# A change to a kernel

A Trainium2 kernel in Tile. Each change is traced through the code before it is run; then its result is given, and at the end why.

## The inputs

From the reference program:

~~~python
D_MODEL = 2048
BATCH = 1
SEQ = 256
DEPTH = 1
GRID_W = 64
CTX_LEN = 256
EPS = 1e-6
A_WIDTH = D_MODEL // 2
A_HEAD = 64
A_HEADS = A_WIDTH // A_HEAD
A_DECAY_RANK = 64
A_ICLR_RANK = 64
A_LN_EPS = 64e-5
B_WIDTH = D_MODEL // 2
B_HEADS = 4
B_KEY = B_WIDTH // 2
B_DK = B_KEY // B_HEADS
B_DV = B_WIDTH // B_HEADS
B_GATE_RANK = 16
B_GATE_NORM = 16.0
B_CHUNK = 64
IN_SIZES = (3 * A_WIDTH, A_WIDTH, 2 * A_DECAY_RANK, 2 * A_ICLR_RANK,
            B_KEY, B_KEY, B_WIDTH, B_WIDTH, 2 * B_GATE_RANK, D_MODEL, D_MODEL)
P_IN = 3 * A_WIDTH + A_WIDTH + 2 * A_DECAY_RANK + 2 * A_ICLR_RANK + 2 * B_KEY + 2 * B_WIDTH + 2 * B_GATE_RANK + 2 * D_MODEL
kernel_name = "hybrid_rwkv7_gla_gated_dit_layer"
_first_inputs = setup_inputs
_narrow_inputs = setup_inputs
~~~

The reference program's inputs, by name, type and shape:

~~~text
x: float32 [1, 256, 2048]
c: float32 [1, 2048]
ctx: float32 [1, 256, 2048]
c_ctx: float32 [2048]
w_mod: float32 [1, 2048, 6144]
b_mod: float32 [1, 6144]
norm_g: float32 [1, 2048]
w_in: float32 [1, 2048, 11552]
conv_w: float32 [1, 3, 3, 3072]
a_w0: float32 [1, 2, 1024]
a_w2: float32 [1, 2, 64, 1024]
a_a0: float32 [1, 2, 1024]
a_a2: float32 [1, 2, 64, 1024]
a_k_k: float32 [1, 1024]
a_k_a: float32 [1, 1024]
a_r_k: float32 [1, 16, 64]
a_lnx_g: float32 [1, 1024]
a_lnx_b: float32 [1, 1024]
b_gk_w2: float32 [1, 2, 16, 512]
b_gk_b: float32 [1, 2, 512]
b_norm_g: float32 [1, 256]
w_a: float32 [1, 1024, 2048]
w_b: float32 [1, 1024, 2048]
w_out: float32 [1, 2048, 2048]
final_g: float32 [2048]
~~~

## The kernel

This version passes the check below. Parts that the changes do not touch are left out, as marked.

~~~python
from contextlib import ExitStack
import concourse.bass as bass
import concourse.tile as tile
from concourse import mybir
from concourse.masks import make_identity
F32 = mybir.dt.float32
F32R = mybir.dt.float32r
BF = mybir.dt.bfloat16
I32 = mybir.dt.int32
AF = mybir.ActivationFunctionType
OP = mybir.AluOpType
AX = mybir.AxisListType
PSUM = bass.MemoryType.PSUM
D = 2048
P = 128
# ... lines 16 to 57 left out
class Claim:
    def __init__(self, group, shape, name, *deps):
        self.group, self.shape, self.name, self.deps = group, shape, name, deps
class Issue:
# ... lines 62 to 66 left out
        self.at, self.rd, self.rings, self.free_at, self.tracks = {}, {}, {}, {}, []
# ... lines 68 to 150 left out
    def tile(self, pool, shape, dt, name, tag, bufs):
        r = self.rings.setdefault((pool.name, tag), [])
        x = pool.tile(shape, dt, name=name, tag=tag, bufs=bufs)
        if len(r) >= bufs:
            self.free_at[x.tensor.name] = self.rd.get(r[-bufs], 0.0)
        r.append(x.tensor.name)
        return x
# ... lines 158 to 170 left out
    def rel(self, x):
        nm = x.tensor.name
        b = self.bank_of.pop(nm)
        self.busy.discard(b)
        self.bank_free[b] = self.rd.get(nm, 0.0)
    def spawn(self, prio, gen, name=""):
        self.n += 1
        tr = [prio, self.n, gen, None, name, 0.0, None]
        self.tracks.append(tr)
        self.tracks.sort(key=lambda x: (x[0]() if callable(x[0]) else x[0], x[1]))
        self.step(tr, None)
    def step(self, tr, send):
# ... lines 183 to 194 left out
        elif isinstance(g, Claim):
            tr[6] = "pe"
            tr[5] = max((self.ready(x) for x in g.deps), default=0.0)
    def when(self, tr):
# ... lines 199 to 201 left out
        if isinstance(g, Claim):
# ... lines 203 to 205 left out
    def run(self, done):
        while not done():
# ... lines 208 to 238 left out
            elif isinstance(g, Claim):
# ... lines 240 to 243 left out
        self.__dict__.update(iss=iss, eng=eng, key=key, lazy=lazy)
# ... lines 245 to 256 left out
        self.iss, self.pool, self.name = iss, pool, pool.name
    def tile(self, shape, dt, name, tag=None, bufs=1):
        if tag is None:
            return self.pool.tile(shape, dt, name=name)
        return self.iss.tile(self.pool, shape, dt, name, tag, bufs)
# ... lines 262 to 266 left out
def hybrid_layer(tc, a, out):
    nc = tc.nc
    es = ExitStack()
    with es:
        es.enter_context(tc.manual_schedule())
        cp = es.enter_context(tc.tile_pool(name="const", bufs=1))
# ... lines 273 to 275 left out
        iss = Issue(ps, {"acc": (0, 1, 2, 3), "pa": (4, 5, 6, 7), "gg": (4, 5, 6, 7), "st": (2,), "u1": (3,), "py": (4,),
                         "g3": (5, 6, 7), "o2": (2, 3),
                         "f4": (0, 1, 2, 3, 4, 5, 6), "s1": (7,), "s2": (6, 7),
                         "xp": (0, 1, 2, 3, 4, 5, 6, 7)})
        rel = iss.rel
        engs = (nc.vector, "dve"), (nc.scalar, "act"), (nc.gpsimd, "pool"), (nc.tensor, "pe"), (nc.sync, "dma")
        V, S, G, T, Q = (Eng(iss, e, k, False) for e, k in engs)
        DV, AC, PO, PE, DM = (Eng(iss, e, k, True) for e, k in engs)
        w_in = a["w_in"][0]
        w_mod = a["w_mod"][0]
        CTX, LAT, ALL = slice(0, 256), slice(256, 512), slice(0, 512)
# ... lines 287 to 356 left out
        m_ab = cp.tile([P, 2, 2, 64], F32, name="m_ab")
        m_r = cp.tile([P, 2, 2, 64], F32, name="m_r")
# ... lines 359 to 381 left out
        def vec_block(k):
            st, n, c0 = vst[k]
            pt = yield Claim("gg", [P, P], "vpt", st)
            yield PE.transpose(pt[:, 0:n], st[0:n, :], ident[0:n, 0:n])
# ... lines 386 to 401 left out
        def const_track():
# ... lines 403 to 412 left out
            for hf in range(2):
                r = slice(64 * hf, 64 * hf + 64)
                o = -64.0 * hf
                lt, le, ge = (J, o, OP.is_gt), (J, o, OP.is_ge), (J, o, OP.is_le)
                rlt, rge = (K, 63.0 - o, OP.is_gt), (K, 63.0 - o, OP.is_le)
                for hd in range(2):
                    isb = hf == hd
                    for dst, d, (src, c, op) in ((m_ab, 0, lt), (m_ab, 1, lt if isb else rlt),
                                                (m_r, 0, le), (m_r, 1, rge if isb else ge)):
# ... lines 422 to 469 left out
        def load_all():
            while st["raws"] - oldest() < NRAW:
# ... lines 472 to 475 left out
                raw = iss.tile(wp, [P, nk, w], F32, "raw", "raw", NRAW)
                Q.dma_start(raw, jb.src[k0 * P:(k0 + nk) * P, c0:c0 + w].rearrange("(k p) c -> p k c", p=P))
                for hf in range(2):
                    halves.append([raw, jb, hf, k0 + hf * nk // 2, nk // 2, w, None, st["raws"], c0])
# ... lines 480 to 488 left out
        def splitter():
            yield lambda: ("mod", 0) in DONE
            while True:
# ... lines 492 to 495 left out
                raw, jb, hf, k0, nk, w = x[:6]
                r = raw[:, hf * nk:(hf + 1) * nk, :]
                H, L = (x[:, k0:k0 + nk, :] for x in jb.hold) if jb.hold else (None, None)
                H = iss.tile(wp, [P, nk, w], F32R, "wH", "wH", NSPLIT) if H is None else H
                yield AC.copy(H, r)
# ... lines 501 to 503 left out
        def stream():
            while True:
# ... lines 506 to 509 left out
                raw, jb, hf, k0, nk, w = x[:6]
# ... lines 511 to 527 left out
        def three(o, k, sw, H, L, xH, xL, first, last, **kw):
            if sw:
                return [PE.matmul(o, xH, H, start=first, stop=False, **kw), PE.matmul(o, xH, L, start=False, stop=False, **kw),
                        PE.matmul(o, xL, H, start=False, stop=last, **kw)]
            return [PE.matmul(o, H, xH, start=first, stop=False, **kw), PE.matmul(o, H, xL, start=False, stop=False, **kw),
                    PE.matmul(o, L, xH, start=False, stop=last, **kw)]
        def add_cm(src, c0, which, sl, prio, fn, take=None, skip=False, bank="acc"):
            n = sl.stop - sl.start
            def mm(ts, H, L, k0, nk, c0):
                rH, rL, o = (hH, hL, 0) if which == "h" else (lH, lL, 0) if "lat" in DONE else (hH, hL, 256)
                cl = slice(sl.start + o, sl.stop + o)
# ... lines 539 to 546 left out
            jobs.append(Job(src, [(k0, 8, c0, P) for k0 in range(0, KT, 8)], [Claim(bank, [P, n], "acc")], mm,
                            lambda ts: iss.spawn(prio, fn(ts[0]), "cm"), take=take, skip=skip))
        hready = [0]
        DONE = set()
        xT = sp.tile([P, KT, 512], F32, name="xT")
        def norm_track():
# ... lines 553 to 558 left out
            for q in range(4):
                for tt in range(4):
                    iss.spawn(2, flip_track(q, tt, rs), "flip")
        def flip_track(q, tt, rs):
            x = xts[tt][:, 512 * q:512 * q + 512]
            yield DV.tensor_scalar(x, x, rs[:, tt:tt + 1], None, op0=OP.mult)
            pt = yield Claim("xp", [P, 4, P], "xpt", x)
            yield [PE.transpose(pt[:, k, :], x[:, k * P:k * P + P], ident) for k in range(4)]
            yield (AC.copy if (q + tt) % 4 else DV.tensor_copy)(xT[:, 4 * q:4 * q + 4, tt * P:tt * P + P], pt)
            rel(pt)
            DONE.add(("x", q, tt))
        def mod_track():
            yield lambda: "cs" in DONE
            n = 0
            for k0, nk in KGROUPS:
                for b0 in (k0, 16 + k0):
                    bank = yield Claim("s1", [P, 2, 2 * P], "pg", wms[n])
                    pg = bank[:, 0]
                    for r in range(2 * nk):
                        wm = wms[n]
                        yield [PE.matmul(pg[32 * k:32 * k + 32, :], cs[:, 4 * r + k, :], wm[:, k, :],
# ... lines 580 to 582 left out
                    iss.spawn(0, mod_block(bank, b0, nk), "mod")
        def mod_block(bank, b0, nk):
            gv = sp.tile([P, nk * P], F32, name="gv", tag="gv", bufs=1)
            yield AC.copy(gv, bank[:, 0])
            pt = bank[:, 1].rearrange("p (j g m) -> p j g m", j=nk, g=4)
            yield [PE.transpose(pt[:, j].rearrange("p g m -> p (g m)"), gv[:, j * P:j * P + P], ident) for j in range(nk)]
# ... lines 589 to 591 left out
            yield DV.tensor_tensor(mv, mv, vv("b_mod", b0, nk)[:, :, None].to_broadcast([P, nk, 2]), op=OP.add)
            DONE.add(("mod", b0))
        def mod_cols(group, gv, w, b0, nk):
            pm = yield Claim(group, [P, nk, 2], "pm", gv)
            yield [PE.matmul(pm[:, j, :], gv[:, j * P:j * P + P], w, start=True, stop=True) for j in range(nk)]
            yield DV.tensor_tensor(modv[:, b0:b0 + nk, :], pm, vv("b_mod", b0, nk)[:, :, None].to_broadcast([P, nk, 2]),
# ... lines 598 to 600 left out
        def apply_track():
            for k0, nk in KGROUPS:
                yield lambda: ("mod", k0) in DONE and ("mod", 16 + k0) in DONE and all(("x", k0 // 4, t) in DONE for t in range(4))
                sc = sp.tile([P, 4, 2], F32, name="sc", tag="sc", bufs=2)[:, 0:nk, :]
                yield DV.scalar_tensor_tensor(sc, modv[:, 16 + k0:16 + k0 + nk, :], 1.0,
                                              vv("norm_g", k0, nk)[:, :, None].to_broadcast([P, nk, 2]),
                                              op0=OP.add, op1=OP.mult)
                for j in range(nk):
# ... lines 609 to 612 left out
                    yield AC.copy(hH[:, kt, :], xT[:, kt, :])
# ... lines 614 to 674 left out
        def gk_track(h, gp):
# ... lines 676 to 685 left out
            for d in range(2):
                pg = yield Claim("gg", [P, 512], "pgk", gl["lg"], w2s)
                yield PE.matmul(pg, w2s[:, d, :], gl["lg"], start=True, stop=True)
                b = vv("b_gk_b", 4 * d + h)
                yield AC.activation(ge[:, d, :], pg, AF.Abs, bias=b)
                yield DV.tensor_scalar(gm[:, d, :], pg, b, 0.0, op0=OP.add, op1=OP.min)
                rel(pg)
# ... lines 693 to 697 left out
        def gla_track(h, gp):
# ... lines 699 to 701 left out
            def parts(src, name):
                H, L = (gp.tile([P, 2, P], F32R, name=name + x, tag="kT" + x, bufs=1) for x in "HL")
                yield AC.copy(H, src)
                yield DV.tensor_sub(L, src, H)
                return H, L
            pa = yield Claim("pa", [P, 2, 2, 64], "pa")
            qds, Ss = [], []
            for d in range(2):
                gi = gm[:, d, :]
                cx = gp.tile([P, 257], F32, name="cx", tag="cx", bufs=1)
                if d == 0:
                    yield DV.memset(cx[:, 256:257], 0.0)
                    yield DV.tensor_tensor_scan(cx[:, 0:256][:, ::-1], gl["ones"], gi[:, CTX][:, ::-1], 0.0,
                                                op0=OP.mult, op1=OP.add)
                    cxs = cx[:, 1:257]
                else:
                    yield DV.memset(cx[:, 0:1], 0.0)
                    yield DV.tensor_tensor_scan(cx[:, 1:257], gl["ones"], gi[:, CTX], 0.0, op0=OP.mult, op1=OP.add)
# ... lines 720 to 723 left out
                gll = gi[:, LAT]
# ... lines 725 to 734 left out
                pk = yield Claim("gg", [P, 2, P], "pk", ks)
                yield [PE.transpose(pk[:, tt, :], ks[:, tt * P:tt * P + P], ident) for tt in range(2)]
# ... lines 737 to 747 left out
                pS = yield Claim("gg", [P, 256], "pS", kH, kL, vH, vL)
# ... lines 749 to 751 left out
                yield AC.copy(Sd[:, order[0], :], pS)
                rel(pS)
                b = []
                for c in range(4):
                    cs_ = slice(64 * c, 64 * c + 64)
                    pr = 64 * (c % 2)
                    b.append(PE.matmul(pa[pr:pr + 64, c // 2, d, :], ki[:, cs_], qd[:, cs_], start=True, stop=True))
                yield b
                pk = yield Claim("gg", [P, 2, P], "pk2", kl)
                yield [PE.transpose(pk[:, tt, :], kl[:, tt * P:tt * P + P], ident) for tt in range(2)]
                kH, kL = yield from parts(pk, "kl")
                rel(pk)
                for n in range(3):
                    c, c1 = order[n], order[n + 1]
                    pr = half(c % 2)
                    pS = yield Claim("gg", [P, 256], "pS2", kH, kL)
# ... lines 768 to 774 left out
            yield DV.tensor_tensor(am, pa, m_g[:, None, :, :].to_broadcast([P, 2, 2, 64]), op=OP.mult)
            rel(pa)
            at = am[:, :, 0, :]
            yield DV.tensor_tensor(at, am[:, :, 0, :], am[:, :, 1, :], op=OP.add)
            for par in range(2):
                pr = half(par)
                yield AC.copy(atH[pr, :, pr], at[pr])
                yield DV.tensor_sub(atL[pr, :, pr], at[pr], atH[pr, :, pr])
            ons = []
            for tt in range(2):
                po = yield Claim("gg", [P, 256], "po", atH, atL, *Ss)
                b = three(po, 0, True, vH[:, 2 + tt, :], vL[:, 2 + tt, :], atH[:, tt, :], atL[:, tt, :], True, False,
                          skip_group_check=True)
                for d in range(2):
                    for par in range(2):
                        c = 2 * tt + par
                        b.append(PE.matmul(po[half(par), :], qds[d][:, 64 * c:64 * c + 64], Ss[d][:, c, :], start=False, stop=d == 1,
                                           skip_group_check=True))
                yield b
                on = gp.tile([P, 256], F32, name="on", tag="on", bufs=2)
                sq = gp.tile([P, 1], F32, name="osq", tag="osq", bufs=2)
                yield AC.activation(on, po, AF.Square, accum_out=sq)
                yield DV.tensor_scalar(sq, sq, 1.0 / 256, 1e-6, op0=OP.mult, op1=OP.add)
                rs = yield from rsqrt(gp, sq, [P, 1], "ro")
                yield DV.tensor_scalar(on, po, rs, None, op0=OP.mult)
                rel(po)
                ons.append(on)
            DONE.add(("gla1", h))
            for j in range(2):
                yield lambda: ("b", 2 * h + j) in szs
                pT = yield Claim("gg", [P, 2, P], "pT", *ons)
                yield [PE.transpose(pT[:, tt, :], ons[tt][:, j * P:j * P + P], ident) for tt in range(2)]
                sz = szs.pop(("b", 2 * h + j))
                yield DV.scalar_tensor_tensor(sz, pT.rearrange("p a b -> p (a b)"), bnh[:, j:j + 1], sz,
                                              op0=OP.mult, op1=OP.mult)
                rel(pT)
                yield DM.dma_start(yb[:, 2 * h + j, :], sz)
                S_sz.n += 1
            DONE.add(("gla", h))
        def chunk(i, d):
            return i if d == 0 else (3 - i if i < 4 else 11 - i)
        def pieces(b, n):
            n = int(n)
            for i in range(0, len(b), n):
                yield b[i:i + n]
        def ch(ap):
            return ap.rearrange("p (c t) -> p c t", t=64)
        def half(hd):
            return slice(64 * hd, 64 * hd + 64)
        def rows(p):
            return half(p % 2), half(1 - p % 2)
# ... lines 826 to 832 stand in the diff
            wH = fp.tile([P, 2, 2, P], F32R, name="wh", tag="wh", bufs=1)
            yield PO.tensor_copy(wH, wl)
            wL = RW["wlo"]
            yield [PO.tensor_tensor(wL[half(d), :, d, :], wl[half(d), :, d, :], wH[half(d), :, d, :], op=OP.subtract)
                   for d in range(2)]
            def low_rank(o, i, d):
                return [PE.matmul(o, wH[:, i, d, :], low[:, i, d, :], start=True, stop=False),
                        PE.matmul(o, wL[:, i, d, :], low[:, i, d, :], start=False, stop=True)]
            kc = fp.tile([P, 512], F32, name="kc", tag="kc", bufs=1)
            Q.dma_start(kc, kv[p][0])
            ar = RW["ar"]
            sq = iss.tile(fp, [P, 512], F32, "sq", "t0", 2)
            yield AC.activation(sq, kc, AF.Square, scale=vv("a_k_k", p))
            pq = yield Claim("g3", [P, 512], "pq", sq)
            yield PE.matmul(pq, bo, sq, start=True, stop=True)
            rs = iss.tile(fp, [P, 512], F32, "rs", "t0", 2)
            yield [AC.activation(rs, pq, AF.Ln, bias=e12), AC.activation(rs, rs, AF.Exp, scale=-0.5)]
            rel(pq)
            kn = fp.tile([P, 512], F32, name="kn", tag="kn", bufs=1)
            yield DV.scalar_tensor_tensor(kn, kc, vv("a_k_k", p), rs, op0=OP.mult, op1=OP.mult)
            Dt = xp.tile([P, 8, 2], F32, name="Dt", tag="Dt", bufs=3)
            yield lambda: p == 0 or all((x, p - 1) in DONE for x in ("gg", "bt", "bv"))
            k0 = fp.tile([P, 256], F32, name="k0", tag="k0", bufs=1)
            bks, exps = [], []
            for d in range(2):
                dr = slice(64 * d, 64 * d + 64)
                pw = yield Claim("g3", [P, 512], "pw", wL, wH)
                yield low_rank(pw, 0, d)
                tw = iss.tile(fp, [P, 512], F32, "tw", "t0", 2)
                yield AC.activation(tw, pw, AF.Tanh, scale=0.5, bias=w0h[:, 8 * d + p:8 * d + p + 1])
                rel(pw)
                pal = yield Claim("g3", [P, 512], "pal", wL, wH)
                yield low_rank(pal, 1, d)
                yield DV.tensor_scalar(tw, tw, 1.0, None, op0=OP.add)
                C = iss.tile(fp, [P, 512], F32, "C", "C", 1)
                yield chunk_cumsum(C, tw, d == 1)
                ta = iss.tile(fp, [P, 512], F32, "ta", "t1", 2)
                yield AC.activation(ta, pal, AF.Tanh, scale=0.5, bias=a0h[:, 8 * d + p:8 * d + p + 1])
                rel(pal)
                eC = iss.tile(fp, [P, 8, 65], F32, "eC", "eC", 2)
                if d == 0:
                    yield DV.memset(eC[:, :, 0:1], 1.0)
                    inc, exc, end = eC[:, :, 1:65], eC[:, :, 0:64], eC[:, :, 64]
                else:
                    yield DV.memset(eC[:, :, 64:65], 1.0)
                    inc, exc, end = eC[:, :, 0:64], eC[:, :, 1:65], eC[:, :, 0]
                yield [AC.activation(inc, ch(C), AF.Exp, scale=-KDEC), AC.activation(C, C, AF.Exp, scale=KDEC)]
                t1 = iss.tile(fp, [P, 512], F32, "t1", "t2", 1)
                yield DV.scalar_tensor_tensor(t1, ta, 1.0, kn, op0=OP.add, op1=OP.mult)
                for g in range(2):
                    e4 = end[:, 4 * g:4 * g + 4]
                    yield DV.tensor_copy(Dt[:, 4 * g:4 * g + 4, d], e4 if d == 0 else e4[:, ::-1])
                bk = iss.tile(fp, [P, 8, 2, 64], F32, "bk", "bk", 2)
                yield AC.activation(ta, ta, AF.Identity, scale=kah[:, p:p + 1], bias=kai[:, p:p + 1])
                xb = p % 2
                bo_ = bk[:, :, xb, :] if d == 0 else bk[:, :, xb, ::-1]
                yield DV.scalar_tensor_tensor(bo_, ch(t1), -0.5, ch(C), op0=OP.mult, op1=OP.mult)
                kd = iss.tile(fp, [P, 512], F32, "kd", "t1", 2)
                yield DV.tensor_tensor(kd, kc, ta, op=OP.mult)
                yield DV.tensor_tensor(bk[:, :, 1 - xb, :], ch(kd), ch(C), op=OP.mult)
                if d == 0:
                    yield AC.copy(k0, kd[:, LAT])
                else:
                    yield DV.tensor_tensor(k0, k0, kd[:, LAT], op=OP.add)
                bks.append(bk)
                exps.append((inc, exc))
                iss.spawn(3, bt_track(p, d, bk), "bt")
            yield lambda: p == 0 or ("gg", p - 1) in DONE and ("aq", p - 1) in DONE
            kn8 = kn.rearrange("p (h i t) -> p i h t", h=2, t=64)
            for d in range(2):
                ao = ar[:, d, :, 0:2, :] if d == 0 else ar[:, d, ::-1, 0:2, ::-1]
                yield DV.tensor_tensor(ao, kn8, exps[d][1].rearrange("p (h i) t -> p i h t", h=2), op=OP.mult)
            yield lambda: p in rcs
            rc = rcs[p]
            for d in range(2):
                yield DV.tensor_tensor(ar[:, d, :, 2, :] if d == 0 else ar[:, d, ::-1, 2, :], ch(rc), exps[d][0][:, 4:8, :], op=OP.mult)
            RW.setdefault(p, {}).update(ar=ar, bks=bks, Dt=Dt)
            DONE.add(("feat", p))
            iss.spawn(4, bv_track(p, xp, rc, k0), "bv")
        def bv_track(p, xp, rc, rk):
            k0 = rk
            yield DV.scalar_tensor_tensor(rk, rc, vv("a_r_k", p), k0, op0=OP.mult, op1=OP.mult)
            S_rc.n += 1
            yield lambda: (p < 2 or ("post", p - 2) in DONE) and ("vc", p) in DONE
            vc = RW["vc", p]
            pb = yield Claim("g3", [P, 256], "pb", rk)
            yield PE.matmul(pb, bo, rk, start=True, stop=True)
            bv = xp.tile([P, 256], F32, name="bv", tag="bv", bufs=2)
            yield DV.tensor_tensor(bv, pb, vc[:, LAT], op=OP.mult)
            rel(pb)
            RW[p]["bv"] = bv
            DONE.add(("bv", p))
            DONE.add(("fe", p))
        def v_track(p, fp):
            yield lambda: p == 0 or ("vdone", p - 1) in DONE and ("bv", p - 1) in DONE
            vc = RW["vc", p] = fp.tile([P, 512], F32, name="vc", tag="vc", bufs=1)
            yield DM.dma_start(vc, kv[p][1])
            DONE.add(("vc", p))
        def past(p, i):
            return lambda: p < 2 or ("st", p - 2, i) in DONE
        def bt_track(p, d, bk):
            BK = RW["BK"][p % 2]
            for g in range(2):
                yield past(p, 4 * g + 3)
                pt = yield Claim("g3", [P, 4, P], "pbt", bk)
                yield [PE.transpose(pt[:, n, :], bk[:, 4 * g + n].rearrange("p a b -> p (a b)"), ident) for n in range(4)]
                o = BK[:, :, 4 * g:4 * g + 4, d, :].rearrange("p h i c -> p i h c")
# ... lines 940 to 974 stand in the diff
                for hd in range(2):
                    pg.append((yield Claim("g3", [P, 2, 2, 2, 64], f"pgl{hd}", *bks, ar)))
                yield [PE.matmul(pg[hd][:, ii, d], bks[d][half(hd), chunk(4 + i + ii, d)].rearrange("p a b -> p (a b)"),
                                 ar[half(hd), d, i + ii, 1:3, :], start=True, stop=True)
                       for ii in range(2) for d in range(2) for hd in range(2)]
# ... lines 980 to 1009 stand in the diff
            hq = int(4)
            for u in range(0, 16, hq):
                yield [PE.matmul(pH[q, u + x, :], RW["GMo"][q, u + x, :], RW["Lin"][q, u + x, :], start=True, stop=True,
                                 tile_position=(q.start, q.start)) for x in range(hq) for q in qs]
            yield AC.copy(GMo, pH[hs])
            rel(pH)
            W = RW["Lin"].rearrange("p a b -> p (a b)").rearrange("p (i u) -> p u i", u=32)
            yield DV.transpose(W[hs].rearrange("p u i -> p i u"), M)
            pZ = yield Claim("g3", [P, 16, 32], "pZ", GMo, Lin)
            for u in range(0, 16, hq):
                yield [PE.matmul(pZ[64 * hd:64 * hd + 32, u + x, :], RW["GMo"][qs[hd], u + x, :], W[qs[hd], 16 + u + x, :],
                                 start=True, stop=True, tile_position=(qs[hd].start, 64 * hd)) for x in range(hq) for hd in range(2)]
            yield lambda: p < 2 or ("sc1", p - 2) in DONE
            for hd in range(2):
                for blk in range(2):
                    r = slice(64 * hd + 32 * blk, 64 * hd + 32 * blk + 32)
                    yield (DV.tensor_copy if hd else AC.copy)(Z[r, :, 32 * blk:32 * blk + 32], W[qs[hd], 16 * blk:16 * blk + 16, :])
                yield (DV.tensor_copy if hd else AC.copy)(Z[64 * hd:64 * hd + 32, :, 32:64], pZ[64 * hd:64 * hd + 32])
            rel(pZ)
            s["Z"] = Z
            DONE.add(("gi", p))
        def aq_track(p, xp):
# ... lines 1032 to 1041 stand in the diff
            yield lambda: ("vc", p) in DONE
            UV, vc = RW["UV"], RW["vc", p]
            vs = rows(p)[1]
            for g in range(2):
                yield lambda: p == 0 or ("st", p - 1, 4 * g + 3) in DONE
                pV = yield Claim("g3", [P, 2, 2, 64], "pV", vc)
                yield [PE.transpose(pV[:, x].rearrange("p h v -> p (h v)"), vc[:, 256 * g + P * x:256 * g + P * x + P], ident)
                       for x in range(2)]
                for par in range(2):
                    i0, i1 = 4 * g + par, 4 * g + 3 - par
                    yield AC.copy(UV[vs, i0:i0 + 3:2, 0], pV[half(par)])
                    yield AC.copy(UV[vs, i1 - 2:i1 + 1:2, 1], pV[half(par), ::-1])
                rel(pV)
            DONE.add(("vdone", p))
            DONE.add(("mv", p))
        def sc_track(p, xp):
            yield lambda: all((x, p) in DONE for x in ("gi", "aq", "mv", "bt")) and (p == 0 or ("sc", p - 1) in DONE)
            s = RW[p]
            Dt, GM, GMr, BK, Z = (s[x] for x in ("Dt", "GM", "GMr", "BK", "Z"))
            UV, rq = RW["UV"], RW["rq"]
            us, vs = rows(p)
            DH = [(d, hd) for d in range(2) for hd in range(2)]
            pY = Sc = None
            for i in range(8):
                if i == 4:
                    pY = yield Claim("py", [P, 4, 64], "pY")
                    yield PE.matmul(pY.rearrange("p c v -> p (c v)"), zb[:, 0:P], zb, start=True, stop=False,
                                    skip_group_check=True)
                p1 = yield Claim("st", [P, 2, 64], "p1", *(UV[:, i, :, hd, :] for hd in range(2)))
                kr = slice(0, P) if i else vs
                b = [PE.matmul(p1[half(hd), d, :], GM[kr, hd, i, d, :], UV[kr, i, d, hd, :], start=True, stop=True)
                     for d, hd in DH]
                if i > 0:
                    SD = xp.tile([P, 2, 64], F32, name="SD", tag="SD", bufs=1)
                    b += [AC.activation(SD[:, d, :], Sc[:, d, :], AF.Copy, scale=Dt[:, i, d:d + 1]) for d in range(2)]
                yield b
                if i >= 4:
                    yield [PE.matmul(pY[half(hd), chunk(i, d) - 4, :], rq[us, d, i - 4, hd, :], UV[us, i, d, hd, :],
                                     start=False, stop=False, skip_group_check=True) for d, hd in DH]
                R = xp.tile([P, 2, 64], F32, name="R", tag="R", bufs=1)
                yield AC.copy(R, p1)
                rel(p1)
                pU = [None, None]
                for hd in range(2):
                    pU[hd] = yield Claim(("st", "u1")[hd], [P, 2, 64], f"pU{hd}", R)
                yield [PE.matmul(pU[hd][half(hd), d, :], Z[half(hd), 2 * i + d, :], R[half(hd), d, :], start=True, stop=True)
                       for d, hd in DH]
                yield [(DV.tensor_copy if hd else AC.copy)(UV[us, i, :, hd, :], pU[hd][half(hd)]) for hd in range(2)]
                rel(pU[0])
                rel(pU[1])
                pS = yield Claim("st", [P, 2, 64], "pSs", *(UV[:, i, :, hd, :] for hd in range(2)))
                yield [PE.matmul(pS[half(hd), d, :], BK[:, hd, i, d, :], UV[:, i, d, hd, :], start=True, stop=True)
                       for d, hd in DH]
                if i >= 4:
                    yield [PE.matmul(pY[half(hd), chunk(i, d) - 4, :], GMr[:, hd, i - 4, d, :], UV[:, i, d, hd, :],
                                     start=False, stop=i == 7, skip_group_check=True) for d, hd in DH]
                Sn = xp.tile([P, 2, 64], F32, name="Sn", tag="Sn", bufs=2)
# ... lines 1099 to 1106 left out
                if i < 7:
                    yield [(AC.copy if hd else DV.tensor_copy)(UV[us, i + 1, :, hd, :], Sn[half(hd)]) for hd in range(2)]
            DONE.add(("sc1", p))
            yield lambda: p == 0 or ("post", p - 1) in DONE
            mu = xp.tile([P, 4], F32, name="mu", tag="mu", bufs=2)
            yield DV.tensor_reduce(mu, pY, axis=AX.X, op=OP.add)
            yield DV.tensor_scalar(mu, mu, 1.0 / 64, None, op0=OP.mult)
            xc = xp.tile([P, 4, 64], F32, name="xc", tag="xc", bufs=1)
            yield DV.tensor_tensor(xc, pY, mu[:, :, None].to_broadcast([P, 4, 64]), op=OP.subtract)
            rel(pY)
            xq = xp.tile([P, 4, 64], F32, name="xq", tag="yt", bufs=1)
            DONE.add(("sc", p))
            yield AC.activation(xq, xc, AF.Square)
            var = xp.tile([P, 4], F32, name="var", tag="var", bufs=2)
            yield DV.tensor_reduce(var, xq, axis=AX.X, op=OP.add)
            yield DV.tensor_scalar(var, var, 1.0 / 64, 64e-5, op0=OP.mult, op1=OP.add)
            rl = yield from rsqrt(xp, var, [P, 4], "rl")
            yield DV.tensor_tensor(xc, xc, rl[:, :, None].to_broadcast([P, 4, 64]), op=OP.mult)
            yield lambda: ("a", p) in szs and ("fe", p) in DONE
            pt = yield Claim("g3", [P, 4, 64], "pyt", xc)
            yield [PE.matmul(pt[half(hd), c, :], xc[half(hd), c, :], ident[half(hd), half(hd)], start=True, stop=True)
                   for c in range(4) for hd in range(2)]
            sz = szs.pop(("a", p))
            yt = xp.tile([P, 256], F32, name="yt", tag="yt", bufs=1)
# ... lines 1131 to 1141 left out
        def y_split(i, k, n, y):
            H, L = mg["yH", i][:, k:k + n, :], mg["yL", i][:, k:k + n, :]
            yield AC.copy(H, y)
# ... lines 1145 to 1148 left out
        def first_mm(ts, H, L, k0, nk, c0):
            j0 = (c0 - C_K) // P
            for k in range(nk):
                kk = k0 + k
                for j in range(H.shape[2] // P):
                    cc = slice(P * j, P * j + P)
                    yield three(ts[j0 + j], kk, False, H[:, k, cc], L[:, k, cc], hH[:, kk, :], hL[:, kk, :],
                                kk == 0, kk == KT - 1)
        def first_done(ts):
            DONE.add("first")
            for j in (0, 1, 3, 4, 5, 6, 2):
                iss.spawn(20, kv_track(ts[j], j, 0), f"kv{j}")
        jobs.append(Job(w_in, [x for q in range(0, KT, 2) for x in
                               ((q, 2, C_K, 512), (q, 2, C_K + 512, P * NFIRST - 512))],
                        [Claim("f4", [P, 512], "acc") for _ in range(NFIRST)], first_mm, first_done,
# ... lines 1164 to 1170 left out
        def low_track(acc, i):
            yield lambda: "lg" in DONE and (i == 0 or ("low", 0) in DONE)
            t = pools["gla"].tile([P, 512], F32, name="lo", tag="ge", bufs=1)
            yield AC.activation(t, acc, AF.Tanh) if i == 0 else AC.copy(t, acc)
            rel(acc)
            for d in range(2):
                dr = slice(64 * d, 64 * d + 64)
                yield AC.copy(low[dr, i, d, :], t[dr])
# ... lines 1179 to 1182 left out
        def lg_track(gp):
            wg = gp.tile([P, 2, 512], F32, name="wg", tag="ge", bufs=1)[:, 0, :].rearrange("p (k c) -> p k c", c=32)
            yield DM.dma_start(wg, w_in[:, C_LG:C_LG + 32].rearrange("(k p) c -> p k c", p=P))
            pg = yield Claim("gg", [P, 512], "plg", wg)
            for k in range(0, KT, 4):
                for x in (hH, hL):
                    yield [PE.matmul(pg[32 * g:32 * g + 32, :], wg[:, k + g, :], x[:, k + g, :].bitcast(F32),
                                     start=k == 0 and x is hH, stop=k == KT - 4 and x is hL) for g in range(4)]
            lg = gp.tile([P, 512], F32, name="lg4", tag="ge", bufs=1)
            yield AC.copy(lg, pg)
            rel(pg)
# ... lines 1194 to 1196 left out
            pg = yield Claim("gg", [P, 512], "pls", lg, sel)
            yield PE.matmul(pg[0:96], sel.rearrange("p a b -> p (a b)"), lg, start=True, stop=True)
            yield AC.copy(gl["lg"], pg[0:96])
            yield DV.tensor_sub(gl["lg"][32:64], pg[32:64], gl["lg"][32:64])
            rel(pg)
            DONE.add("lg")
        def add_head(h):
            def qk(nm, n, h=h):
                def g(acc):
# ... lines 1206 to 1209 left out
                    else:
                        yield AC.copy(x, acc)
# ... lines 1212 to 1217 left out
            def mm(ts, H, L, k0, nk, c0):
                for kx in range(nk):
                    kk = k0 + kx
                    for tt in range(4):
                        tk = slice(tt * P, tt * P + P)
                        yield three(ts[tt // 2][:, tt % 2, :], kk, True, H[:, kx, :], L[:, kx, :], hH[:, kk, tk], hL[:, kk, tk],
                                    kk == 0 and tt % 2 == 0, kk == KT - 1, skip_group_check=True)
            def done(ts):
                def g():
                    yield lambda: h < 1 or ("gla1", h - 1) in DONE
                    vH, vL = (pools["gla"].tile([P, 4, 256], F32R, name=n, tag=n, bufs=1) for n in ("vH", "vL"))
                    for i in range(2):
                        yield AC.copy(vH[:, 2 * i:2 * i + 2, :], ts[i])
# ... lines 1231 to 1234 left out
                iss.spawn(5, g(), "v")
            jobs.append(Job(w_in, [(k0, 4, C_VB + 256 * h, 256) for k0 in range(0, KT, 4)],
                            [Claim("acc", [P, 2, 256], f"pv{i}") for i in range(2)], mm, done))
# ... lines 1238 to 1241 left out
        def gate_track():
# ... lines 1243 to 1248 left out
            for n in range(4):
                ga = pools["gla"].tile([P, 512], F32, name="ga", tag="ga", bufs=1)
                for k in range(KT):
                    if n < 3 or k < KT - 1:
                        yield load(KT * n + k + 1)
                    w, c = gw.pop(0), csl[:, k:k + 1].to_broadcast([P, 512])
# ... lines 1255 to 1259 left out
                yield from mod_cols("gg", ga, one2, 32 + 4 * n, 4)
# ... lines 1261 to 1290 left out
        def add_branch(i):
            for j in range(KT):
                def merge(acc, j=j):
# ... lines 1294 to 1299 left out
                    else:
# ... lines 1301 to 1305 left out
                        yield AC.copy(mg["mH"][:, j, :], mt)
# ... lines 1307 to 1313 left out
                jobs.append(Job(a[("w_a", "w_b")[i]][0], [(0, 8, P * j, P)], [Claim("acc", [P, 256], "acc")], mm,
                                lambda ts, merge=merge: iss.spawn(10, merge(ts[0]), "br"),
# ... lines 1316 to 1319 left out
        def add_out(n):
            c0, w = OUT[n]
            last = n == len(OUT) - 1
            def mm(ts, H, L, k0, nk, c0):
                for kx in range(nk):
                    kk = k0 + kx
                    yield lambda: ("br", 0, kk) in DONE
                    for i in range(1 if last else 2):
                        tk = slice(i * P, i * P + P)
                        yield three(ts[i], kk, True, H[:, kx, :], L[:, kx, :], mg["mH"][:, kk, tk], mg["mL"][:, kk, tk],
                                    kk == 0, kk == KT - 1)
                if last and k0 + nk == KT:
                    iss.spawn(8, out_track(n, 0, ts[0]), "out")
# ... lines 1333 to 1335 left out
            def done(ts):
                for i in range(1 if last else 0, 2):
                    iss.spawn(8, out_track(n, i, ts[i]), "out")
            nk = 1024 // w
            jobs.append(Job(a["w_out"][0], [(k0, nk, c0, w) for k0 in range(0, KT, nk)],
                            [Claim(("acc", "o2")[n % 2], [P, w], f"pout{i}") for i in range(2)], mm, done,
# ... lines 1342 to 1354 left out
            yield AC.activation(jk, yg, AF.Square, accum_out=mg["sq"][i][:, n:n + 1])
            yield PO.tensor_tensor(xs, yg, fg, op=OP.mult)
            DONE.add(("out", n, i))
        iss.spawn(0, cond_track(), "cond")
        iss.spawn(30, const_track(), "const")
        iss.spawn(1, mod_track(), "mods")
        iss.spawn(1, apply_track(), "apply")
        iss.spawn(0, norm_track(), "norm")
        iss.spawn(lambda: 9 if "b0" not in state or sum(1 for x in halves if x[6] is not None) >= 3 else 2.5,
                  splitter(), "split")
        iss.spawn(99, stream(), "dense")
        iss.run(lambda: hready[0] == KT and "const" in DONE)
        ses.close()
        lp = Pool(iss, es.enter_context(tc.tile_pool(name="hlat", bufs=1, reuse_waits="tile")))
        low = lp.tile([P, 2, 2, 512], F32R, name="low")
        lH = lp.tile([P, KT, 256], F32R, name="lH")
        lL = lp.tile([P, KT, 256], F32R, name="lL")
        for n in range(len(OUT)):
            add_out(n)
        pools["com"] = Pool(iss, es.enter_context(tc.tile_pool(name="com", bufs=1, reuse_waits="tile")))
        S_kv.n = 2
        ges = ExitStack()
        gp = pools["gla"] = Pool(iss, ges.enter_context(tc.tile_pool(name="gla", bufs=1, reuse_waits="tile")))
        def lat_track():
            yield lambda: ("mod", 36) in DONE
            for k in range(0, KT, 2):
                yield PO.tensor_copy(lH[:, k:k + 2, :], hH[:, k:k + 2, LAT])
                yield PO.tensor_copy(lL[:, k:k + 2, :], hL[:, k:k + 2, LAT])
            DONE.add("lat")
        iss.spawn(4, gate_track(), "gate")
        iss.spawn(6, lat_track(), "lat")
        gl["w2p"] = gp.tile([96, 2, P], F32, name="w2p")
        V.memset(gl["w2p"], 0.0)
        gl["lg"] = gp.tile([96, 512], F32R, name="lg")
        gl["at"] = [iss.keep(gp.tile([P, 2, P], F32R, name=f"at{x}")) for x in "HL"]
        for x in gl["at"]:
            V.memset(x.bitcast(F32), 0.0)
        gl["ones"] = one2[:, 0:1].to_broadcast([P, 256])
        iss.spawn(3, lg_track(gp), "lg")
        for h in range(4):
            iss.spawn(3, gk_track(h, gp), f"gk{h}")
            iss.spawn(4, gla_track(h, gp), f"gla{h}")
        iss.run(lambda: all(("kv", p, j) in DONE for p in range(8) for j in range(2))
                and all(("gla", h) in DONE and ("mod", 32 + 4 * h) in DONE for h in range(4)) and "lat" in DONE)
        ges.close()
        hes.close()
        state["b0"] = iss.small
        iss.groups["acc"] = (0, 1)
        xes, fes = ExitStack(), ExitStack()
        xp = Pool(iss, xes.enter_context(tc.tile_pool(name="rwx", bufs=1, reuse_waits="tile")))
# ... lines 1405 to 1416 stand in the diff
        RW["Z"] = [iss.keep(xp.tile([P, 16, 64], F32, name=f"Z{i}")) for i in range(2)]
        for z in RW["Z"]:
            for q in (32, 96):
                G.memset(z[q:q + 32, :, 0:32], 0.0)
# ... lines 1421 to 1426 stand in the diff
            iss.spawn(2, sc_track(p, xp), f"sc{p}")
        iss.run(lambda: ("gg", 7) in DONE and ("fe", 7) in DONE)
        fes.close()
        DONE.add("C")
        p1 = Pool(iss, es.enter_context(tc.tile_pool(name="mrg1", bufs=1, side="right", reuse_waits="tile")))
        mg["tgfree", 1], mg["tgfree", 0] = Slots(TG), Slots(TG0)
        mg["mB"] = p1.tile([P, KT, 256], F32, name="mB")
        mg["yH", 1] = p1.tile([P, 8, 256], F32R, name="yH1")
        mg["yL", 1] = p1.tile([P, 8, 256], F32R, name="yL1")
        land = mg["mB"][:, 8:16, :]
        for k in (0, 4):
            Q.dma_start(land[:, k:k + 4, :], yb[:, k:k + 4, :])
        yq, S_yr = [], Slots(YR)
        def y_load():
            for k in range(7):
                yield lambda: ("post", k) in DONE
                yield S_yr.has()
                S_yr.n -= 1
                yr = pools["com"].tile([P, 256], F32, name="yr", tag="rc", bufs=2)
                Q.dma_start(yr, ya[k])
                yq.append(yr)
        def y_track():
            for k in range(0, 8, 2):
                yield from y_split(1, k, 2, land[:, k:k + 2, :])
        def ya_track():
            for k in range(7):
                yield lambda: len(yq) > k
                yield from y_split(0, k, 1, yq[k][:, None, :])
                S_yr.n += 1
        def tgl_track():
            yield lambda: all(("tg", j, i) in DONE for i in range(2) for j in range(KT))
            for i in (1, 0):
                for j in range(KT):
                    yield lambda: i == 1 or "p2" in mg
                    yield mg["tgfree", i].has()
                    mg["tgfree", i].n -= 1
                    tg = (pools["com"] if i else mg["p2"]).tile([P, 256], F32, name="tgl", tag="tg", bufs=TG if i else TG0)
                    Q.dma_start(tg, tgs[j][i])
                    mg["tgl"][i, j] = tg
        mg["tgl"], mg["gbc"], mg["fg"] = {}, [], []
        iss.spawn(7, tgl_track(), "tgl")
        iss.spawn(7, y_track(), "y")
        iss.run(lambda: ("gi", 7) in DONE)
        ies.close()
        mg["p0"] = Pool(iss, es.enter_context(tc.tile_pool(name="mrg0", bufs=1, side="right", reuse_waits="tile")))
        mg["yH", 0] = mg["p0"].tile([P, 8, 256], F32R, name="yH0")
        mg["yL", 0] = mg["p0"].tile([P, 8, 256], F32R, name="yL0")
        iss.spawn(7, y_load(), "yl")
        iss.spawn(7, ya_track(), "ya")
# ... lines 1476 to 1482 left out
        def tail_prep():
# ... lines 1484 to 1486 left out
            pg = yield Claim("g3", [P, P], "pgb", gh)
            yield PE.transpose(pg, gh, ident)
            gr = p2.tile([KT, P], F32, name="gr")
            yield AC.copy(gr, pg[0:KT])
            rel(pg)
# ... lines 1492 to 1501 left out
        def tail(i):
# ... lines 1503 to 1511 left out
            for n in (0, 3, 1, 2):
                x = mg["xs"][i][:, 512 * n:512 * n + 512]
                iss.spawn(1, scale(x, rs, out[0][i * P:i * P + P, 512 * n:512 * n + 512], n == 3), "scale")
# ... lines 1515 to 1517 left out
        iss.spawn(9, tail_prep(), "tail")
        for i in range(2):
            iss.spawn(1, tail(i), "fin")
# ... lines 1521 to 1539 left out
~~~

## The check

Each version is built for the chip and then run in the instruction-level simulator with its race detector on. The run must end, and the outputs must be finite and agree with the reference within bounds. A version can fail by a data race, a semaphore race, a deadlock, NaN or inf, wrong values, a read of memory that it has not written, or a refusal by the build. The simulator fills memory that was never written with NaN and refuses most reads of bytes that still belong to an earlier tile. Tile gives a tile its slot at its first write; tiles of one tag take their slots in the order in which the code first writes them, while other ready work may be reordered; a deadlock over slots is found when the kernel is built.

## Change 1, to the kernel above

~~~diff
--- before.py
+++ after.py
@@ -826,7 +826,7 @@
         RW = {}
         def fe_track(p, fp, xp):
             yield lambda: p == 0 or ("feat", p - 1) in DONE
-            wl = fp.tile([P, 2, 2, P], F32, name="wl", tag="wl", bufs=1)
+            wl = iss.tile(fp, [P, 2, 2, P], F32, "wl", "t0", 2)
             for i, nm in enumerate(("a_w2", "a_a2")):
                 for hf in range(2):
                     Q.dma_start(wl[half(hf), i], a[nm][0][:, :, P * p:P * p + P].rearrange("d r c -> r d c"))
@@ -940,35 +940,50 @@
                 yield AC.copy(o if d == 0 else o[:, ::-1], pt.rearrange("p n (h c) -> p n h c", h=2))
                 rel(pt)
             DONE.add(("bt", p) if ("bt", p, 1 - d) in DONE else ("bt", p, d))
+        def ab_track(p, xp):
+            yield lambda: ("feat", p) in DONE and (p == 0 or ("lin", p - 1) in DONE)
+            ar, bks = RW[p]["ar"], RW[p]["bks"]
+            AB = RW["AB"]
+            xb = p % 2
+            for g in range(2):
+                pa = yield Claim("g3", [P, 4, 2, 64], "pab", *bks, ar)
+                yield [PE.matmul(pa[half(hd), i, d, :], bks[d][half(hd), chunk(4 * g + i, d), xb, :], ar[half(hd), d, i, g, :],
+                                 start=True, stop=True) for i in range(4) for d in range(2) for hd in range(2)]
+                yield DV.tensor_tensor(AB[:, 4 * g:4 * g + 4], pa, RW["m_t"][:, None, None, :].to_broadcast([P, 4, 2, 64]), op=OP.mult)
+                rel(pa)
+            DONE.add(("ab", p))
         def gg_track(p, fp, xp):
-            yield lambda: ("feat", p) in DONE
+            yield lambda: ("ab", p) in DONE
             s = RW[p]
             ar, bks = s["ar"], s["bks"]
             GM, GMr, BK = s["GM"], s["GMr"], s["BK"] = tuple(RW[n][p % 2] for n in ("GM", "GMr", "BK"))
+            vs = rows(p)[1]
+            xk = 1 - p % 2
             left = [6]
             def done():
                 left[0] -= 1
                 if not left[0]:
                     DONE.add(("gg", p))
-            def mask(m, n):
-                return m[:, p % 2, None].to_broadcast([P, n, 2, 64])
+            def mask(m, n, r):
+                return m[r, p % 2, None].to_broadcast([r.stop - r.start, n, 2, 64])
             def ev_c(pg, hd):
-                yield DV.tensor_tensor(GM[:, hd, 0:4], pg, mask(m_ab, 4), op=OP.mult)
+                yield DV.tensor_tensor(GM[vs, hd, 0:4], pg[vs], mask(m_ab, 4, vs), op=OP.mult)
                 rel(pg)
                 done()
             def ev_l(pg, hd, i):
-                yield DV.tensor_tensor(GM[:, hd, 4 + i:6 + i], pg[:, :, :, 0, :], mask(m_ab, 2), op=OP.mult)
-                yield DV.tensor_tensor(GMr[:, hd, i:i + 2], pg[:, :, :, 1, :], mask(m_r, 2), op=OP.mult)
+                yield DV.tensor_tensor(GM[vs, hd, 4 + i:6 + i], pg[vs, :, :, 0, :], mask(m_ab, 2, vs), op=OP.mult)
+                yield DV.tensor_tensor(GMr[:, hd, i:i + 2], pg[:, :, :, 1, :], mask(m_r, 2, slice(0, P)), op=OP.mult)
                 rel(pg)
                 done()
             yield past(p, 3)
             pg = []
             for hd in range(2):
                 pg.append((yield Claim("g3", [P, 4, 2, 64], f"pgc{hd}", *bks, ar)))
-            yield [PE.matmul(pg[hd][half(x), i, d, :], bks[d][half(hd), chunk(i, d), x, :], ar[half(hd), d, i, 0, :],
-                             start=True, stop=True) for i in range(4) for d in range(2) for x in range(2) for hd in range(2)]
+            yield [PE.matmul(pg[hd][vs, i, d, :], bks[d][half(hd), chunk(i, d), xk, :], ar[half(hd), d, i, 0, :],
+                             start=True, stop=True) for i in range(4) for d in range(2) for hd in range(2)]
             for hd in range(2):
                 iss.spawn(3, ev_c(pg[hd], hd), "evc")
+            iss.spawn(3, aq_track(p, xp), "aq")
             for i in (0, 2):
                 yield past(p, 5 + i)
                 pg = []
@@ -980,30 +995,32 @@
                 for hd in range(2):
                     iss.spawn(3, ev_l(pg[hd], hd, i), "evl")
         def inv_track(p, fp, xp):
-            yield lambda: ("gg", p) in DONE and (p < 2 or ("gi", p - 2) in DONE)
+            yield lambda: ("ab", p) in DONE and (p < 2 or ("gi", p - 2) in DONE)
             s = RW[p]
-            GM, Z = s["GM"], RW["Z"][p % 2]
-            h0 = u0 = 64 * (p % 2)
+            AB, Z = RW["AB"], RW["Z"][p % 2]
+            h0 = 64 * (p % 2)
             hs = slice(h0, h0 + 64)
             qs = [slice(h0 + 32 * hd, h0 + 32 * hd + 32) for hd in range(2)]
             Lin, M, GMo = (RW[n][hs] for n in ("Lin", "M", "GMo"))
             for hd in range(2):
                 for blk in range(2):
-                    r = slice(u0 + 32 * blk, u0 + 32 * blk + 32)
+                    r = slice(64 * hd + 32 * blk, 64 * hd + 32 * blk + 32)
                     cc = slice(32 * blk, 32 * blk + 32)
                     yield AC.copy(RW["Lin"][qs[hd]].rearrange("p t u -> p u t")[:, 16 * blk:16 * blk + 16, :],
-                                  GM[r, hd, :, :, cc].rearrange("p i d t -> p (i d) t"))
+                                  AB[r, :, :, cc].rearrange("p i d t -> p (i d) t"))
             yield DV.transpose(M.rearrange("p i c -> p (i c)"), Lin.rearrange("p t u -> p (t u)"))
             for hd in range(2):
-                yield AC.copy(RW["GMo"][qs[hd]], GM[u0:u0 + 32, hd, :, :, 32:64].rearrange("p i d t -> p (i d) t"))
-            iss.spawn(3, aq_track(p, xp), "aq")
+                yield AC.copy(RW["GMo"][qs[hd]], AB[64 * hd:64 * hd + 32, :, :, 32:64].rearrange("p i d t -> p (i d) t"))
+            DONE.add(("lin", p))
+            yield lambda: p == 0 or ("sub", p - 1) in DONE
             for j in range(1, 31):
                 n = 31 - j
-                tm = fp.tile([P, 256], F32, name="tm", tag="tm", bufs=2)
+                tm = fp.tile([P, 256], F32, name="tm", tag="tm", bufs=1)
                 tv = tm[hs, 0:n * j].rearrange("p (a b) -> p a b", b=j)
                 yield PO.tensor_tensor(tv, M[:, j + 1:32, j:j + 1].to_broadcast([64, n, j]),
                                        M[:, j:j + 1, 0:j].to_broadcast([64, n, j]), op=OP.mult)
                 yield PO.tensor_tensor(M[:, j + 1:32, 0:j], M[:, j + 1:32, 0:j], tv, op=OP.add)
+            DONE.add(("sub", p))
             yield PO.memset(M.rearrange("p i c -> p (i c)")[:, ::33], 1.0)
             yield DV.transpose(Lin.rearrange("p u c -> p c u"), M.rearrange("p i c -> p c i"))
             pH = yield Claim("g3", [P, 16, 32], "pH", Lin)
@@ -1032,10 +1049,12 @@
             s = RW[p]
             ar, GM, rq = s["ar"], s["GM"], RW["rq"]
             us = rows(p)[0]
-            for hd in range(2):
-                for g in range(2):
+            for g in range(2):
+                yield past(p, 3 + 4 * g)
+                for hd in range(2):
                     for d in range(2):
                         yield DM.dma_start(GM[us, hd, 4 * g:4 * g + 4, d, :], ar[half(hd), d, :, g, :])
+            for hd in range(2):
                 yield DM.dma_start(rq[us, :, :, hd, :], ar[half(hd), :, :, 2, :])
             DONE.add(("aq", p))
         def mv_track(p, fp, xp):
@@ -1405,12 +1424,16 @@
         fp = Pool(iss, fes.enter_context(tc.tile_pool(name="rwf", bufs=1, side="right", reuse_waits="tile")))
         ies = ExitStack()
         ip = Pool(iss, ies.enter_context(tc.tile_pool(name="rwi", bufs=1, reuse_waits="tile")))
-        for n, sh in (("Lin", [P, 32, 32]), ("M", [P, 32, 32]), ("GMo", [P, 16, 32])):
+        for n, sh in (("Lin", [P, 32, 32]), ("M", [P, 32, 32]), ("GMo", [P, 16, 32]), ("AB", [P, 8, 2, 64])):
             RW[n] = iss.keep(ip.tile(sh, F32, name=n))
         RW["ar"] = iss.keep(xp.tile([P, 2, 4, 3, 64], F32, name="ar"))
         RW["rq"] = iss.keep(xp.tile([P, 2, 4, 2, 64], F32, name="rq"))
         for n, sh in (("GM", [P, 2, 8, 2, 64]), ("BK", [P, 2, 8, 2, 64]), ("GMr", [P, 2, 4, 2, 64])):
             RW[n] = [iss.keep(xp.tile(sh, F32, name=f"{n}{i}")) for i in range(2)]
+        m_t = ip.tile([P, 64], F32, name="m_t")
+        for hf in range(2):
+            V.tensor_copy(m_t[half(hf)], m_ab[half(hf), hf, 0, :])
+        RW["m_t"] = m_t
         RW["wlo"] = iss.keep(fp.tile([P, 2, 2, P], F32R, name="wlo"))
         G.memset(RW["wlo"].bitcast(F32), 0.0)
         RW["UV"] = iss.keep(xp.tile([P, 8, 2, 2, 64], F32, name="UV"))
@@ -1421,6 +1444,7 @@
         for p in range(8):
             iss.spawn(3.2, fe_track(p, fp, xp), f"fe{p}")
             iss.spawn(3, v_track(p, ip), f"v{p}")
+            iss.spawn(3, ab_track(p, xp), f"ab{p}")
             iss.spawn(6, gg_track(p, ip, xp), f"gg{p}")
             iss.spawn(3, inv_track(p, ip, xp), f"inv{p}")
             iss.spawn(4, mv_track(p, ip, xp), f"mv{p}")
~~~

### Trace

1. The hunks, in order.
- `fe_track`: `wl` moves from its own tag to tag `t0` (2 slots), shared with `sq`, `rs`, `tw`.
- New `ab_track`: claims one `g3` bank `pa` [P,4,2,64] per `g`, issues 16 matmuls into it, and writes the new tile `AB` masked by `m_t`.
- `gg_track`: waits on `("ab", p)`, writes only rows `vs` of `GM`; the `pgc` matmuls drop the `x` loop; `aq_track` is spawned here.
- `inv_track`: reads `AB` in place of `GM`; new flags `lin`, `sub`; `tm` goes to `bufs=1`.
- `aq_track`: `past(p, 3 + 4 * g)` stands before the `GM[us]` DMAs.
- Setup: `AB` [P,8,2,64] and `m_t` [P,64] in pool `ip`; `ab_track` is spawned per `p`.

2. Tag `t0`. Per `p` the order of tiles is `wl`, `sq`, `rs`, `tw`(d=0), `tw`(d=1). `wl` is 2·2·128·4 = 2048 B per partition, the size of `sq`. `rs` can take the slot of `wl`, whose readers are `PO.tensor_copy(wH, wl)` and the `wL` subtraction. Both are traced before `rs` and depend on nothing from `rs`. `tw`(0) can follow `sq`, read by the `pq` matmul. `tw`(1) can follow `rs`, read by `kn`. `wl` of p+1 can follow `tw`(0), read by `chunk_cumsum`, and `tw`(1) of p holds its slot only until its own cumsum. Can the sync queue block on the `wl` DMA? It is traced after `("feat", p - 1)`, so the release it needs comes from earlier instructions. No slot cycle forms.

3. The `ab_track` bank. `pa` is 4·2·64·4 = 2048 B, exactly one bank. The list is `for i ... for d ... for hd`, with `hd` innermost. For g=0, p=0:
- i=0, d=0, hd=0: operands `bks[0][0:64, 0, 0, :]` and `ar[0:64, 0, 0, 0, :]`, output `pa[0:64, 0, 0, :]`. Tile: row 0, column 0.
- i=0, d=0, hd=1: operands on partitions 64:128, output `pa[64:128, 0, 0, :]`. Tile: row 64, column 64.
- The last pair, i=3, d=1, `chunk(3,1)=0`, has the same two tile positions.

So matmuls from two different row tiles alternate back to back into one bank.

4. Is that a bank conflict? The Trainium skill, "PSUM — Partial Sum Buffer", quotes the tiling guide that different row tiles cannot access one bank at the same time. Its measured collision is for two row tiles writing one bank × quadrant, and it measures engine pairs on different quadrants of a bank as clean. Here row tile 0 writes quadrants 0 and 1 only, and row tile 64 writes quadrants 2 and 3 only, on every trip. No bank × quadrant is touched by both. The old `pgc` code needed a bank per `hd` because `pg[hd][half(x)]` made each row tile write all four quadrants. The diagonal layout of `pa` is also that of `pt[half(hd), c, :]` in the unchanged `pyt` list, though the quadrant count is what settles it. The coarser bank-wide wording remains a residual risk.

Every matmul has `start=True, stop=True`, so cleared written-bits lose nothing. All 128 partitions × 4 × 2 × 64 are written before the DVE read, which has one PSUM input.

5. Values of `AB`. The old block was `GM[us, hd, i, d, :]` with `us = half(p % 2)`, the `xb` half of `bk`. For g=0 the old right operand was `ar[half(hd), d, i, 0, :]`; the new one is `ar[.., i, g=0, :]`. For g=1 the old latent matmul took `chunk(4 + i + ii, d)` with `ar[.., 1:3, :]`, of which index 1 went to `GM`; the new one takes `chunk(4 + i, d)` with index 1. These agree. The head now sits on partitions `half(hd)`, and `inv_track` reads `64 * hd + 32 * blk`: 0, 32, 64, 96, which matches. `GMo` reads `AB[64 * hd:64 * hd + 32, :, :, 32:64]`, the first 32 rows of each head.

6. The mask. The old mask on rows `us` was `m_ab[half(xb), xb, d]`, the case `isb = hf == hd`. There `(m_ab, 0, lt)` and `(m_ab, 1, lt if isb else rlt)` give `lt` for both `d`. `m_t[half(hf)] = m_ab[half(hf), hf, 0, :]` is `lt` with offset `o = -64 * hf`, local to each half, so one mask broadcast over `d` suffices. `m_ab` is traced before this point, since `iss.run` waited for `"const" in DONE`. The instruction that fills `m_ab` is among the lines left out.

7. `AB` is a single buffer. `ab_track(p)` waits for `("lin", p - 1)`, added after the last `AC.copy` from `AB`; the writes are therefore traced after the reads and Tile orders them. `inv_track(p)` overwrites rows `hs` of `Lin`, `M`, `GMo` only after `("gi", p - 2)`, as before.

8. `GM` rows. `ev_c` and `ev_l` write `GM[vs]`; `aq_track` writes `GM[us]`; the partitions are disjoint. `ev_c` reads `pg[vs]`, and the matmuls write `pg[hd][vs]` with `xk = 1 - p % 2` and `vs = half(1 - p % 2)`: the same half as the old `x`. The unwritten `pg[us]` is never read. `mask(m_ab, 4, vs)` broadcasts to [64,4,2,64], the shape of `GM[vs, hd, 0:4]`. Each row tile still has its own bank.

Before, `aq` was held behind `gg` and so behind `past(p, 7)`. Now g=0 waits for `("st", p-2, 3)` and g=1 for `("st", p-2, 7)`, which cover the reads of `GM[kr, hd, i]` for i=0..3 and 4..7. `sc_track(p)` reads all of `GM` at i>0, so both halves must be traced first.

9. Is `gg` still traced before `sc_track`? Its gate lists `"gi", "aq", "mv", "bt"`, not `gg`. Earlier `gi` implied `gg` through `inv_track`'s wait; that link is removed. `aq` implies only that the `pgc` matmuls were issued. `ev_c` is spawned before `aq` at priority 3, but the latent groups come later at priority 6. Between `("ab", p)` and `gi` lie four copies, 61 serial GpSimd instructions, three transposes and two matmul rounds. The rest of `gg_track` is two claims of two banks and a few DVE instructions, gated by `past(p, 7)`, which `aq` also needs. `ev_l` output is first read at i=4, four serial scan steps after `sc_track` starts. The margin is large, but it rests on the left-out issue model. The trace order is fixed at build time.

10. `rq[us]`, shared by parity rows: p and p-2 use the same rows. The `rq` DMAs follow `past(p, 7)`, and the read of `rq` at i=7 comes before the end of that trip. The line adding `("st", p, i)` is left out.

11. `ar` reuse. `fe_track(p+1)` writes `ar` after `("gg", p)` and `("aq", p)`; `gg` implies `ab`, so all three readers precede it. The `bk` slots wait on `gg`, `bt`, `bv` likewise.

12. `tm` with one slot. `("sub", p - 1)` serialises the loops; each `tv` is written, then read, before the next tile. Largest `n * j` is 16·15 = 240 ≤ 256. `inv(p)` waits on `sub(p-1)` holding no bank.

13. Banks and space. `g3` has three banks; `ab_track` holds one and releases it with no further claim. `gg_track` holds one while claiming a second, as before, and starts only after `ab` has released. SBUF: `AB` +4096 B, `m_t` +256 B, `wl` −2048 B, `tm` −1024 B, net +1280 B per partition; the total cannot be formed.

14. Weighing. No fault is certain. The riskiest new access is the pair of row tiles writing `pa`, closed by `pa[half(hd), i, d, :]`, which keeps them in separate quadrants. Next come the lost `gg` link before `sc_track`, covered by timing margin in the trace order, and the small SBUF growth. The version is expected to pass.

Verdict before the run: it passes the check (chance of passing: 72 in 100).

### Result

The version passed the check. It also gave the right result on a Trainium2 chip.

## Why change 1 passed

A near version deadlocked:

~~~text
DeadlockException: Deadlock detected!
Tile tm_8230 (needed by I-8244, InstTensorTensor from kernel.py::251) is waiting for a slot of tag 'tm' (without tag= or offset=, a tile's tag is its name) of pool 'rwi' (bufs=1); all of that tag's slots are held by tm_8224.
Tile raw_8428 (needed by I-8429, InstDMACopy from kernel.py::251) is waiting for a slot of tag 'raw' (without tag= or offset=, a tile's tag is its name) of pool 'w' (bufs=3); all of that tag's slots are held by raw_7866, raw_8088, raw_8176.
If the tiles on a line above must be live at the same time, raise bufs= for their tag or give some of them another tag.
  line 1558, in kernel: with tile.TileContext(nc) as tc:
~~~

From that version to this one:

~~~diff
--- before.py
+++ after.py
@@ -1013,4 +1013,5 @@
                 yield AC.copy(RW["GMo"][qs[hd]], AB[64 * hd:64 * hd + 32, :, :, 32:64].rearrange("p i d t -> p (i d) t"))
             DONE.add(("lin", p))
+            yield lambda: p == 0 or ("sub", p - 1) in DONE
             for j in range(1, 31):
                 n = 31 - j
@@ -1020,4 +1021,5 @@
                                        M[:, j:j + 1, 0:j].to_broadcast([64, n, j]), op=OP.mult)
                 yield PO.tensor_tensor(M[:, j + 1:32, 0:j], M[:, j + 1:32, 0:j], tv, op=OP.add)
+            DONE.add(("sub", p))
             yield PO.memset(M.rearrange("p i c -> p (i c)")[:, ::33], 1.0)
             yield DV.transpose(Lin.rearrange("p u c -> p c u"), M.rearrange("p i c -> p c i"))
~~~

The place nearest to breaking is the substitution loop of `inv_track`, where `tm` drops to `bufs=1`. Each trip writes a new `tm` tile on GpSimd and reads it in that track's next GpSimd instruction, so the single slot is freed only after that read. `inv_track(p)` waits for `("gi", p - 2)`, not for p-1, so two tracks can be in their loops together. In the kernel before the change `bufs=2` covered this: at most two tracks, each holding one `tm` between write and read.

The rule comes from the code and the message: a tile's first write needs a free slot, and the holder's reader must be able to run first. `yield lambda: p == 0 or ("sub", p - 1) in DONE`, with `DONE.add(("sub", p))` after the loop, lets only one track take `tm` tiles at a time.

The near version lacks exactly these two lines. `tm_8230`, needed by the tensor-tensor `I-8244`, waits for the slot held by `tm_8224`. Likely these belong to tracks p and p-1, with `I-8244` issued between the write and the read of `tm_8224`, under `tc.manual_schedule()`. `tc.manual_schedule()` keeps the written order on GpSimd, so the read waits behind the stalled write. The `raw` line is likely a consequence of that stall.

The trace in hindsight. Step 12 decided it: "`("sub", p - 1)` serialises the loops", though it did not spell out the two-track cycle, and step 14 did not list it among the risks. Step 9 miscounts the copies: between `("ab", p)` and `gi` the code has thirteen copies (four into `Lin`, two into `GMo`, one from `pH`, six into `Z`), not four, which only understates its margin.

Step 9 rested on the left-out issue model, steps 6 and 10 on left-out lines, and step 13 could not form the space total. The pass settles, for this build, that the lost `gg` link before `sc_track` left the order right and that the added 1280 B fit. Step 4's two row tiles writing `pa` in separate quadrants raised no conflict in the simulator; the chip run gave the right result.

To carry over. When a change cuts a tag to `bufs=1`, list every track that can take tiles of that tag at the same time, and find the gate that keeps one track's write from being issued between another's write and read on the same in-order engine.
